# A change to a kernel

A Trainium2 kernel in Tile. Each change is traced through the code before it is run; then its result is given, and at the end why.

## The inputs

From the reference program:

~~~python
D_MODEL = 2048
BATCH = 1
SEQ = 512
DEPTH = 1
D_MIX = D_MODEL
D_SGU = D_MIX // 2
D_NA = D_MIX - D_SGU
SGU_CHUNK = 128
SGU_GROUP = 128
SGU_GROUPS = D_SGU // SGU_GROUP
NA_HEAD_DIM = 64
NA_HEADS = D_NA // NA_HEAD_DIM
GRID_W = 64
NA_KH_MAX = 8
NA_KW = 16
NA_QC = 16
NA_KC = NA_QC + NA_KW
IN_SPLITS = (D_SGU, 2 * D_SGU, 3 * D_SGU, 3 * D_SGU + D_NA, 3 * D_SGU + 2 * D_NA, 3 * D_SGU + 3 * D_NA)
D_IN = 3 * D_SGU + 4 * D_NA
DEEPNORM_ALPHA = (2 * DEPTH) ** 0.25
DEEPNORM_BETA = (8 * DEPTH) ** -0.25
ADA_SCALE = 0.1
LN_EPS = 1e-5
kernel_name = "hybrid_sgu_natten_deepnorm_adaln"
_first_inputs = setup_inputs
_narrow_inputs = setup_inputs
_drawn_inputs = setup_inputs
def setup_inputs(seed: int = 0) -> dict:
    key = jax.random.key(seed)
    ks = jax.random.split(key, 14)
    f32 = jnp.float32
    n = lambda k, s: jax.random.normal(k, s, f32)
    return {
        "x": n(ks[0], (BATCH, SEQ, D_MODEL)),
        "c": n(ks[1], (BATCH, D_MODEL)),
        "w_ada": n(ks[2], (DEPTH, D_MODEL, 3 * D_MODEL)) * (D_MODEL ** -0.5) * ADA_SCALE,
        "b_ada": n(ks[3], (DEPTH, 3 * D_MODEL)) * 0.01,
        "w_in": n(ks[4], (DEPTH, D_MODEL, D_IN)) * (D_MODEL ** -0.5),
        "sgu_norm_g": 1.0 + 0.02 * n(ks[5], (DEPTH, D_SGU)),
        "sgu_norm_b": 0.02 * n(ks[6], (DEPTH, D_SGU)),
        "w_spatial": n(ks[7], (DEPTH, SGU_GROUPS, SGU_CHUNK, SGU_CHUNK)) * (SGU_CHUNK ** -0.5),
        "b_spatial": 1.0 + 0.02 * n(ks[8], (DEPTH, SGU_GROUPS, SGU_CHUNK)),
        "rpb": 0.1 * n(ks[9], (DEPTH, NA_HEADS, 2 * NA_KH_MAX - 1, 2 * NA_KW - 1)),
        "w_out": n(ks[10], (DEPTH, D_MIX, D_MODEL)) * (D_MIX ** -0.5) * DEEPNORM_BETA,
        "ln_g": 1.0 + 0.02 * n(ks[11], (DEPTH, D_MODEL)),
        "ln_b": 0.02 * n(ks[12], (DEPTH, D_MODEL)),
    }
def setup_inputs(seed=0):
    import zlib
    import numpy as np
    out = dict(_first_inputs(seed))
    spreads = {}
    factors = {'b_ada': 8.0,
     'sgu_norm_g': 8.0,
     'sgu_norm_b': 8.0,
     'b_spatial': 8.0,
     'rpb': 8.0,
     'ln_g': 2.905,
     'ln_b': 2.906}
    for name, (base, spread) in spreads.items():
        noise = np.random.default_rng([zlib.crc32(name.encode()), seed]).standard_normal(out[name].shape)
        drawn = base * np.exp(spread * noise) if base else spread * noise
        out[name] = __import__('jax').numpy.asarray(drawn.astype(out[name].dtype))
    for name, factor in factors.items():
        out[name] = (out[name] * factor).astype(out[name].dtype)
    return out
def setup_inputs(seed=0):
    out = dict(_narrow_inputs(seed))
    wider = {'sgu_norm_g': 5.23,
     'sgu_norm_b': 5.03,
     'b_spatial': 5.85,
     'rpb': 4.42,
     'ln_g': 3.27,
     'ln_b': 3.27}
    for name, times in wider.items():
        mean = out[name].mean()
        out[name] = (mean + times * (out[name] - mean)).astype(out[name].dtype)
    return out
def setup_inputs(seed=0):
    import zlib
    import numpy as np
    out = dict(_drawn_inputs(seed))
    spreads = {}
    factors = {}
    for name, (base, spread) in spreads.items():
        noise = np.random.default_rng([zlib.crc32(name.encode()), seed]).standard_normal(out[name].shape)
        drawn = base * np.exp(spread * noise) if base else spread * noise
        out[name] = __import__('jax').numpy.asarray(drawn.astype(out[name].dtype))
    for name, factor in factors.items():
        out[name] = (out[name] * factor).astype(out[name].dtype)
    return out
~~~

## The kernel

This version passes the check below.

~~~python
from contextlib import ExitStack
import concourse.bass as bass
import concourse.tile as tile
from concourse import mybir
from concourse.masks import make_identity
from concourse._compat import with_exitstack
F32 = mybir.dt.float32
F32R = mybir.dt.float32r
AF = mybir.ActivationFunctionType
ALU = mybir.AluOpType
AX = mybir.AxisListType
PSUM = bass.MemoryType.PSUM
P = 128
D = 2048
T = 512
NK = D // P
NT = T // P
ALPHA = 2.0 ** 0.25
EPS = 1e-5
DH = 64
RPB_LEN = 512
COL_U, COL_V, COL_ZA = 0, 1024, 2048
COL_Q, COL_K, COL_VB, COL_ZB = 3072, 4096, 5120, 6144
RAW = 4
ADA = 6
AHEAD = 2
DEPTH = [2, 1, 3]
KGROUPS = [(k, 2) for k in range(0, NK, 2)]
POINTS = [0, 1, 2, 3, 4, 5, 6, 7, 10, 11, 12]
FIRST = [0, 0, 1, 2, 3, 4, 6, 6, 9, 9, 10]
LASTS = [0, 0, 1, 1, 1, 1, 1, 0, 1, 0]
PACE = (1.2, 3.2)
PACE_GATE = (1.6, 2)
SPLIT = [1280, 1280, 1280, 1536]
GRID = dict(r=8, c=16)
QUERIES = [(0, 192), (64, 320), (192, 448), (320, 512)]
SLOTS = [0, 192, 448, 704, 896]
def run(main, side, pace=1, start=0):
    for i, _ in enumerate(main):
        if i >= start:
            for _ in range(int((i - start + 1) / pace) - int((i - start) / pace)):
                next(side, None)
    for _ in side:
        pass
@with_exitstack
def hybrid_kernel(ctx: ExitStack, tc: tile.TileContext, x, c, w_ada, b_ada_cols, b_gate, w_in,
                  sgu_g, sgu_b, w_sp, b_sp, rpb, band_mask, w_out, ln_g, ln_b, out):
    nc = tc.nc
    pin = tc.keep_in_program_order
    const = ctx.enter_context(tc.tile_pool(name="const", bufs=1))
    wst = ctx.enter_context(tc.tile_pool(name="wst", bufs=3))
    ps_m = ctx.enter_context(tc.tile_pool(name="ps_m", bufs=4, space=PSUM))
    ps_x = ExitStack()
    rings = {"x": [ps_x.enter_context(tc.tile_pool(name="ps_x", bufs=4, space=PSUM))], "m": [ps_m]}
    turn = [0]
    def bank(ring="x"):
        turn[0] += ring == "m"
        pool = rings[ring][turn[0] % 5 == 0 if len(rings[ring]) > 1 else 0]
        return pool.tile([P, T], F32, name="ps" + ring, tag=ring)
    x_v = x.rearrange("(n p) d -> n p d", p=P)
    out_v = out.rearrange("(n p) d -> n p d", p=P)
    w_in_v = w_in.rearrange("(k p) n -> p k n", p=P)
    w_out_v = w_out.rearrange("(k p) n -> p k n", p=P)
    w_ada_v = w_ada.rearrange("(k p) n -> p k n", p=P)
    c_sb = const.tile([P, NK], F32, name="c_sb")
    nc.sync.dma_start(out=c_sb, in_=c)
    bada = const.tile([P, 2, NK], F32, name="bada")
    nc.scalar.dma_start(out=bada, in_=b_ada_cols.rearrange("p (s k) -> p s k", s=2))
    nc.vector.tensor_scalar(out=bada[:, 1, :], in0=bada[:, 1, :], scalar1=1.0, scalar2=None, op0=ALU.add)
    one = const.tile([P, 1], F32, name="one")
    nc.vector.memset(one, 1.0)
    mask = const.tile([P, 80], F32, name="mask")
    nc.scalar.dma_start(out=mask, in_=band_mask)
    nc.scalar.activation(out=c_sb, in_=c_sb, func=AF.Silu)
    ident = const.tile([P, P], F32, name="ident")
    make_identity(nc, ident)
    mhalf = const.tile([P, 16], F32, name="mhalf")
    nc.vector.memset(mhalf, -0.5)
    h_hi = const.tile([P, NK, T], F32R, name="h_hi")
    h_lo = const.tile([P, NK, T], F32R, name="h_lo")
    gate1 = const.tile([P, D], F32, name="gate1")
    def tok(t):
        return slice(t * P, (t + 1) * P)
    def rsqrt_var(var, n, rstd):
        t = wst.tile([P, n], F32, name="vareps", tag="vareps", bufs=2)
        nc.vector.tensor_scalar(out=t, in0=var, scalar1=EPS, scalar2=None, op0=ALU.add)
        nc.gpsimd.tensor_tensor(out=rstd, in0=t, in1=mhalf[:, :n], op=ALU.pow)
    plan = []
    loaded = []
    ready = []
    at = [0, 0]
    ada_before, ada_tiles, ada_load = [], [], [None]
    hold = [None]
    depth = [AHEAD + 1]
    def plan_group(src, pieces, ks, lo):
        for k0 in ks:
            plan.append((src, k0, pieces, lo))
    def gate_part(step):
        return step // 2, slice((step % 2) * 1024, (step % 2 + 1) * 1024)
    def pump():
        while True:
            w_room = at[0] < len(plan) and len(loaded) < RAW
            a_room = bool(ada_before) and len(ada_tiles) < ADA
            if a_room and (ada_before[0] <= at[0] or not w_room):
                ada_load[0](ada_tiles)
                ada_before.pop(0)
            elif w_room and (not ada_before or ada_before[0] > at[0]):
                load_w()
            else:
                return
    def load_w():
        what = plan[at[0]]
        at[0] += 1
        if isinstance(what, int):
            j, cs = gate_part(what)
            raw = wst.tile([P, 1024], F32, name="rawg", tag="raw", bufs=RAW)
            nc.sync.dma_start(out=raw, in_=w_ada_v[:, j, 2 * D + cs.start:2 * D + cs.stop])
        else:
            src, k0, pieces, _ = what
            raw = wst.tile([P, 1024], F32, name="raw", tag="raw", bufs=RAW)
            o = 0
            for c0, w in pieces:
                nc.sync.dma_start(out=raw[:, o:o + 2 * w].rearrange("p (k w) -> p k w", k=2), in_=src[:, k0:k0 + 2, c0:c0 + w])
                o += 2 * w
        loaded.append(raw)
    def split_w():
        pump()
        if not loaded:
            load_w()
        what = plan[at[1]]
        at[1] += 1
        raw = loaded.pop(0)
        if isinstance(what, int):
            j, cs = gate_part(what)
            nc.vector.scalar_tensor_tensor(out=gate1[:, cs], in0=raw, scalar=c_sb[:, j:j + 1], in1=gate1[:, cs],
                                           op0=ALU.mult, op1=ALU.add)
            return
        _, k0, pieces, lo = what
        shape = [P, 1024]
        if len(plan) - 6 < at[1] <= len(plan) - 2:
            hi = hold[0].tile(shape, F32R, name="khi", tag="khi", bufs=4)
            low = hold[0].tile(shape, F32R, name="klo", tag="klo", bufs=4)
        else:
            hi = wst.tile(shape, F32R, name="whi", tag="whi", bufs=AHEAD + 1)
            low = wst.tile(shape, F32R, name="wlo", tag="wlo", bufs=AHEAD + 1)
        nc.scalar.copy(out=hi, in_=raw)
        eng = nc.gpsimd if lo == "pool" else nc.vector
        eng.tensor_tensor(out=low, in0=raw, in1=hi.bitcast(F32), op=ALU.subtract)
        ready.append((hi, low, k0, [w for _, w in pieces]))
    def next_w():
        while at[1] < len(plan) and len(ready) < depth[0]:
            split_w()
        return ready.pop(0)
    def mm3(ps, wl, i, kl, chan_major, first, last, part=slice(0, T)):
        hi, lo, k0, widths = wl
        kk = k0 + kl
        col, o = i * P if chan_major else part.start, 0
        for w in widths:
            if col < w:
                break
            col, o = col - w, o + 2 * w
        cs = slice(o + kl * w + col, o + kl * w + (col + P if chan_major else part.stop))
        if chan_major:
            trip = ((hi[:, cs], h_hi[:, kk, :]), (hi[:, cs], h_lo[:, kk, :]), (lo[:, cs], h_hi[:, kk, :]))
        else:
            trip = ((h_hi[:, kk, tok(i)], hi[:, cs]), (h_hi[:, kk, tok(i)], lo[:, cs]), (h_lo[:, kk, tok(i)], hi[:, cs]))
        for j, (a, b) in enumerate(trip):
            nc.tensor.matmul(ps, lhsT=a, rhs=b, start=first and j == 0, stop=last and j == 2)
    def open_bank(ps):
        nc.tensor.matmul(ps, lhsT=zeros, rhs=zeros[:, 0:1].to_broadcast([1, T]), start=True, stop=False)
    def mm_vz(ps, wl, i, kl, first, last):
        if i >= 2:
            mm3(ps, wl, i, kl, True, first, last)
            return
        hi, lo, k0, (w, _) = wl
        cs = slice(kl * w, (kl + 1) * w)
        if first:
            open_bank(ps)
        for t in range(2):
            a_hi, a_lo = [h[:, k0 + kl, 2 * i + t:T:4] for h in (h_hi, h_lo)]
            for j, (a, b) in enumerate(((a_hi, hi), (a_hi, lo), (a_lo, hi))):
                nc.tensor.matmul(ps[:, t * w:(t + 1) * w], lhsT=a, rhs=b[:, cs], start=False, stop=last and t == 1 and j == 2)
    def project(kind, evac):
        pss = [bank("m") for _ in range(4)]
        for ch in range(8):
            wl = next_w()
            for i in range(4):
                for kl in range(2):
                    ends = ch + kl == 0, ch == 7 and kl == 1
                    if kind == "vz":
                        mm_vz(pss[i], wl, i, kl, *ends)
                    else:
                        mm3(pss[i], wl, i, kl, kind == "c", *ends)
                if ch == 7:
                    evac(i, pss[i])
                yield
    KQ = [[(COL_K + q * 256, 256), (COL_Q + q * 256, 256)] for q in range(4)]
    VZ = [[(COL_VB + q * 256, 256), (COL_ZB + q * 256, 256)] for q in range(4)]
    EVEN = list(range(0, NK, 2))
    for k in EVEN:
        quarters = [[(COL_V, 512)], [(COL_U, 512)], [(COL_ZA, 512)]]
        quarters.insert(3 if k else 0, VZ[0])
        for pieces in quarters:
            plan_group(w_in_v, pieces, [k], "pool")
    for q in range(4):
        if q:
            plan_group(w_in_v, VZ[q], EVEN, "dve")
        for k in EVEN:
            plan_group(w_in_v, KQ[q], [k], "pool" if k == 12 else "dve")
    first_gate = len(plan) - 48
    for step in range(32):
        plan.insert(first_gate + (step // 2) * 5 + 3 * (step % 2), step)
    for col in (COL_V, COL_U, COL_ZA):
        plan_group(w_in_v, [(col + 512, 512)], EVEN, "dve")
    for cg in range(4):
        plan_group(w_out_v, [(cg * 512, 512)], [8, 10, 12, 14, 0, 2, 4, 6], "dve")
    ya = ctx.enter_context(tc.tile_pool(name="ya", bufs=1))
    y_a0 = ya.tile([P, 4, T], F32, name="y_a0")
    y_a0 = [y_a0[:, i, :] for i in range(4)]
    mid = ExitStack()
    zero = mid.enter_context(tc.tile_pool(name="zero", bufs=1))
    zeros = zero.tile([1, P], F32R, name="zeros")
    nc.vector.memset(zeros.bitcast(F32), 0.0)
    spool = mid.enter_context(tc.tile_pool(name="spool", bufs=1))
    def room(i, dtype=F32):
        return spool.tile([P, 1024], dtype, name="s", tag=f"s{i}")
    def four(*rooms):
        return [t[:, i * T:(i + 1) * T] for t in map(room, rooms) for i in range(2)]
    acc_v = four(0, 1)
    acc_z = four(2, 3)
    accs = [(acc_v, False), (y_a0, True), (acc_z, True)]
    with tc.tile_pool(name="ph1", bufs=1) as ph1:
        ada_groups = [(0, 1), (1, 1)] + KGROUPS[1:]
        ada_plan = [(k0, nk, j0, 4 // nk) for k0, nk in ada_groups for j0 in range(0, NK, 4 // nk)]
        ada_at = [0]
        def load_ada(tiles):
            k0, nk, j0, step = ada_plan[ada_at[0]]
            ada_at[0] += 1
            w = nk * P
            wt = ph1.tile([P, step, 2, w], F32, name="wada", tag="ada", bufs=ADA)
            for s in range(2):
                nc.sync.dma_start(out=wt[:, :, s, :],
                                  in_=w_ada_v[:, j0:j0 + step, s * D + k0 * P:s * D + k0 * P + w])
            tiles.append(wt)
        ada_load[0] = load_ada
        for k0, nk in ada_groups:
            ada_before += [2 * k0] * (4 * nk)
        def ada_next():
            if not ada_tiles:
                pump()
            return ada_tiles.pop(0)
        modc = ph1.tile([P, 2, NK], F32, name="modc")
        xt = ph1.tile([P, NT, D], F32, name="xt")
        def ada_dve(k0, nk):
            w = nk * P
            step = 4 // nk
            part = [ph1.tile([P, 2, 2 * P], F32, name="acc_ada", tag="acc_ada", bufs=4)[:, :, :w] for _ in range(2)]
            for j0 in range(0, NK, step):
                wt = ada_next()
                for j in range(j0, j0 + step):
                    cj = c_sb[:, j:j + 1]
                    acc = part[j % 2]
                    if j < 2:
                        nc.vector.tensor_scalar(out=acc, in0=wt[:, j - j0], scalar1=cj, scalar2=None, op0=ALU.mult)
                    else:
                        nc.vector.scalar_tensor_tensor(out=acc, in0=wt[:, j - j0], scalar=cj, in1=acc, op0=ALU.mult, op1=ALU.add)
                pump()
                yield
            nc.vector.tensor_tensor(out=acc, in0=acc, in1=part[0], op=ALU.add)
            pc = bank()[:, :2 * nk].rearrange("p (s k) -> p s k", s=2)
            for s in range(2):
                for i in range(nk):
                    nc.tensor.matmul(pc[:, s, i:i + 1], lhsT=acc[:, s, i * P:(i + 1) * P], rhs=one, start=True, stop=True)
            nc.vector.tensor_tensor(out=modc[:, :, k0:k0 + nk], in0=pc, in1=bada[:, :, k0:k0 + nk], op=ALU.add)
            yield
        def make_h(kk, direct=False):
            xn = xt[:, :, kk * P:(kk + 1) * P]
            hf = ph1.tile([P, NT, P], F32, name="hf", tag="hf", bufs=2)
            h_hi_k, h_lo_k = [h[:, kk, :].rearrange("p (n k) -> p n k", n=NT) for h in (h_hi, h_lo)]
            sc, bi = modc[:, 1, kk:kk + 1], modc[:, 0, kk:kk + 1]
            if direct:
                nc.scalar.activation(out=h_hi_k, in_=xn, func=AF.Identity, scale=sc, bias=bi)
                pin(nc.vector.tensor_scalar(out=hf, in0=xn, scalar1=sc, scalar2=bi, op0=ALU.mult, op1=ALU.add))
            else:
                nc.scalar.activation(out=hf, in_=xn, func=AF.Identity, scale=sc, bias=bi)
                nc.scalar.copy(out=h_hi_k, in_=hf)
            nc.vector.tensor_tensor(out=h_lo_k, in0=hf, in1=h_hi_k.bitcast(F32), op=ALU.subtract)
        def prepare():
            for k0, nk in ada_groups:
                yield from ada_dve(k0, nk)
                for kk in range(k0, k0 + nk):
                    make_h(kk, k0 < 2)
                    yield
        prep = prepare()
        def advance(n):
            for _ in range(n):
                next(prep, None)
        mv = ph1.tile([P, NT, 2], F32, name="mv")
        rstd = ph1.tile([P, NT], F32, name="rstd")
        for n in range(NT):
            for i in range(0, D, 1024):
                nc.sync.dma_start(out=xt[:, n, i:i + 1024], in_=x_v[n][:, i:i + 1024])
        def first_norm(n):
            xn = xt[:, n, :]
            st = ph1.tile([P, 4, 6], F32, name="st", tag="st", bufs=2)
            for i in range(4):
                nc.vector.bn_stats(out=st[:, i, :], in_=xn[:, i * 512:(i + 1) * 512])
            nc.vector.bn_aggr(out=mv[:, n, :], in_=st)
            nc.gpsimd.tensor_scalar(out=mv[:, n, 0:1], in0=mv[:, n, 0:1], scalar1=-1.0, scalar2=0.0, op0=ALU.mult, op1=ALU.add)
            nc.gpsimd.tensor_scalar(out=rstd[:, n:n + 1], in0=mv[:, n, 1:2], scalar1=1.0, scalar2=EPS, op0=ALU.mult, op1=ALU.add)
            nc.gpsimd.tensor_tensor(out=rstd[:, n:n + 1], in0=rstd[:, n:n + 1], in1=mhalf[:, 0:1], op=ALU.pow)
            for q in range(4):
                cs = slice(q * T, (q + 1) * T)
                nc.gpsimd.tensor_scalar(out=xn[:, cs], in0=xn[:, cs], scalar1=mv[:, n, 0:1], scalar2=rstd[:, n:n + 1],
                                        op0=ALU.add, op1=ALU.mult)
                pt = bank().rearrange("p (i k) -> p i k", i=4)
                for i in range(4):
                    nc.tensor.transpose(pt[:, i, :], xn[:, q * T + i * P:q * T + (i + 1) * P], ident)
                nc.scalar.copy(out=xn[:, cs].rearrange("p (i k) -> p i k", i=4), in_=pt)
                yield
        for n in range(NT - 1):
            for _ in first_norm(n):
                pass
        lasts = first_norm(NT - 1)
        for what in LASTS:
            next(prep if what else lasts, None)
        depth[0] = 3
        while at[1] < 2:
            split_w()
        res = [bank("m") for _ in range(4)]
        def group(gi):
            for q in range(4):
                wl = next_w()
                for i in range(4):
                    ps = res[i] if q == 3 else bank()
                    for kl in range(2):
                        if q == 3:
                            mm_vz(ps, wl, i, kl, False, gi == len(KGROUPS) - 1 and kl == 1)
                        else:
                            mm3(ps, wl, i, kl, accs[q][1], kl == 0, kl == 1)
                    if q < 3:
                        acc = accs[q][0]
                        nc.vector.tensor_tensor(out=acc[i], in0=ps, in1=acc[i], op=ALU.add)
                    yield
        def first_group():
            wz, wv = next_w(), next_w()
            pv = [bank() for _ in range(3)]
            for i in range(4):
                mm_vz(res[i], wz, i, 0, True, False)
            for i in range(3):
                mm3(pv[i], wv, i, 0, False, True, False)
            advance(6)
            for i in range(4):
                mm_vz(res[i], wz, i, 1, False, False)
            yield
            for i in range(4):
                if i == 3:
                    pv.append(bank())
                    mm3(pv[i], wv, i, 0, False, True, False)
                mm3(pv[i], wv, i, 1, False, False, True)
                nc.scalar.copy(out=acc_v[i], in_=pv[i])
                yield
            for acc, cm in accs[1:]:
                wl = next_w()
                for i in range(4):
                    ps = bank()
                    for kl in range(2):
                        mm3(ps, wl, i, kl, cm, kl == 0, kl == 1)
                    nc.scalar.copy(out=acc[i], in_=ps)
                    yield
        for gi in range(len(KGROUPS)):
            if gi:
                depth[0] = DEPTH[min(gi, 2)] if gi < len(KGROUPS) - 1 else AHEAD + 1
            points = POINTS if gi else FIRST
            for i, _ in enumerate(group(gi) if gi else first_group()):
                advance(points.count(i))
    ps_x.close()
    rings["x"][0] = ctx.enter_context(tc.tile_pool(name="ps_x2", bufs=3, space=PSUM))
    rings["m"].append(ctx.enter_context(tc.tile_pool(name="ps_m5", bufs=1, space=PSUM)))
    nc.gpsimd.memset(gate1, 0.0)
    nc.scalar.dma_start(out=gate1[0:1, :], in_=b_gate)
    def sgu(half, v, y, gB, bB, wsT, bs, sv):
        hs = slice(half * 512, (half + 1) * 512)
        wsT, bs, sv = [t.rearrange("p (g q) -> p g q", g=4) for t in (wsT, bs, sv)]
        nc.scalar.dma_start(out=gB, in_=sgu_g[:, hs].to_broadcast([P, 512]))
        nc.scalar.dma_start(out=bB, in_=sgu_b[:, hs].to_broadcast([P, 512]))
        nc.scalar.dma_start(out=wsT, in_=w_sp[:, half * 4:(half + 1) * 4, :])
        nc.scalar.dma_start(out=bs, in_=b_sp[:, hs].rearrange("o (g p) -> o g p", g=4).to_broadcast([P, 4, P]))
        for n in range(4):
            mvs = wst.tile([P, 4, 2], F32, name="mvs", tag="mvs", bufs=2)
            rs = wst.tile([P, 4], F32, name="rss", tag="rss", bufs=2)
            st = wst.tile([P, 4, 6], F32, name="sts", tag="sts", bufs=2)
            for g in range(4):
                nc.vector.bn_stats(out=st[:, g, :], in_=v[n][:, tok(g)])
                nc.vector.bn_aggr(out=mvs[:, g, :], in_=st[:, g, :])
            rsqrt_var(mvs[:, :, 1], 4, rs)
            yield
            for g in range(4):
                nc.vector.tensor_scalar(out=v[n][:, tok(g)], in0=v[n][:, tok(g)], scalar1=mvs[:, g, 0:1],
                                        scalar2=rs[:, g:g + 1], op0=ALU.subtract, op1=ALU.mult)
            nc.gpsimd.tensor_tensor(out=v[n], in0=v[n], in1=gB, op=ALU.mult)
            nc.gpsimd.tensor_tensor(out=v[n], in0=v[n], in1=bB, op=ALU.add)
            yield
        yield
        for g in range(4):
            ps = bank()
            for n in range(4):
                nc.tensor.matmul(ps[:, tok(n)], lhsT=v[n][:, tok(g)], rhs=wsT[:, g, :], start=True, stop=True)
            nc.vector.tensor_tensor(out=sv, in0=ps.rearrange("p (n q) -> p n q", n=4),
                                    in1=bs[:, g:g + 1, :].to_broadcast([P, 4, P]), op=ALU.add)
            nc.vector.tensor_tensor(out=y[g], in0=sv.rearrange("p n q -> p (n q)"), in1=y[g], op=ALU.mult)
            yield
    yb = mid.enter_context(tc.tile_pool(name="yb", bufs=1))
    y_b = [[t[:, i, :] for i in range(4)] for t in [yb.tile([P, 4, T], F32, name=f"y_b{i}") for i in range(2)]]
    att_ctx = ExitStack()
    att = att_ctx.enter_context(tc.tile_pool(name="att", bufs=2))
    def evac_kq(kq):
        k2, klo, q2 = kq
        half = [slice(0, 64), slice(64, 128)]
        def f(i, ps):
            pr = i % 2
            for hd in range(2):
                own, other = half[hd], half[1 - hd]
                if i < 2:
                    pv = ps[own].rearrange("p (k t) -> p t k", t=4)
                    t = k2[:, 2 * pr + hd, :].rearrange("p (t k) -> p t k", t=4)
                    nc.scalar.copy(out=t[own], in_=pv)
                    nc.scalar.copy(out=t[other], in_=pv)
                    nc.vector.tensor_tensor(out=klo[own, pr, :].rearrange("p (t k) -> p t k", t=4), in0=pv,
                                            in1=t[own].bitcast(F32), op=ALU.subtract)
                else:
                    pv = ps[own].rearrange("p (r c t) -> p t c r", **GRID)
                    t = q2[:, 2 * pr + hd, :].rearrange("p (t c r) -> p t c r", **GRID)
                    nc.scalar.copy(out=t[own], in_=pv)
                    nc.vector.tensor_tensor(out=t[other], in0=pv, in1=t[own].bitcast(F32), op=ALU.subtract)
        return f
    def y_slot(qi, pr):
        return y_b[qi // 2][(qi % 2) * 2 + pr]
    def evac_vz(qi, vb):
        def f(i, ps):
            if i >= 2:
                nc.scalar.activation(out=y_slot(qi, i - 2).rearrange("p (t c r) -> p t c r", **GRID),
                                     in_=ps.rearrange("p (r c t) -> p t c r", **GRID), func=AF.Silu)
            else:
                nc.scalar.copy(out=vb[:, 2 * i:2 * i + 2, :], in_=ps.rearrange("p (t c) -> p t c", t=2))
        return f
    v_hi = att.tile([P, 4, 4, P], F32R, name="v_hi", bufs=1)
    v_lo = att.tile([P, 4, 4, 64], F32R, name="v_lo", bufs=1)
    nc.vector.memset(v_hi[:, :, :, 64:].bitcast(F32), 1.0)
    def attention(qi, kq, vb):
        k2, klo, q2 = kq
        def scores(pr, hd, s, top):
            h, rows = 2 * pr + hd, slice(64 * hd, 64 * hd + 64)
            tt = att.tile([P, 256], F32, name="tt", tag="tt")
            nc.scalar.dma_start(out=tt, in_=rpb[qi * 4 + h])
            bm = att.tile([P, 640], F32, name="bm", tag="bm", bufs=2)
            ttv = tt.rearrange("p (r j) -> p j r", r=8)
            for o, j0, n in ((0, 8, 24), (24, 0, 32), (56, 0, 24)):
                nc.gpsimd.tensor_tensor(out=bm[:, o * 8:(o + n) * 8].rearrange("p (j r) -> p j r", r=8), in0=ttv[:, j0:j0 + n],
                                        in1=mask[:, o:o + n].rearrange("p (j o) -> p j o", o=1).to_broadcast([P, n, 8]), op=ALU.add)
            yield
            for half in range(2):
                ps = bank()
                o = SLOTS[2 * half]
                for t in range(2 * half, 2 * half + 2):
                    po = ps[:, SLOTS[t] - o:SLOTS[t + 1] - o]
                    q, keys = slice(*QUERIES[t]), tok(t)
                    nc.tensor.matmul(po, lhsT=k2[:, h, keys], rhs=q2[:, h, q], start=True, stop=False)
                    nc.tensor.matmul(po, lhsT=klo[rows, pr, keys], rhs=q2[rows, h, q], start=False, stop=True)
                nc.vector.scalar_tensor_tensor(out=s[:, o:o + 448], in0=ps[:, :448], scalar=DH ** -0.5,
                                               in1=bm[:, 192 * half:192 * half + 448], op0=ALU.mult, op1=ALU.add)
                yield
            twice = s[:, 64:832].rearrange("p (i b k) -> p i b k", i=3, b=2)
            nc.vector.tensor_tensor(out=top[:, 64:448].rearrange("p (i k) -> p i k", i=3), in0=twice[:, :, 0], in1=twice[:, :, 1], op=ALU.max)
            nc.gpsimd.tensor_copy(out=ends(top), in_=ends(s))
            yield
        def ends(a):
            n = a.shape[-1] // 64
            return a.rearrange("p (i k) -> p i k", k=64)[:, 0:n:n - 1]
        def maxima(top, out):
            nc.vector.transpose(out, top)
            r = att.tile([P, 32], F32, name="r", tag="rr", bufs=1)
            nc.vector.tensor_reduce(out=r, in_=out.rearrange("p (b k) -> p b k", k=32), axis=AX.X, op=ALU.max)
            yield
            g = att.tile([32, 4, 32], F32, name="g", tag="g", bufs=1)
            for q in range(4):
                nc.vector.tensor_copy(out=g[:, q], in_=r[32 * q:32 * q + 32])
            m = att.tile([P, 32], F32, name="m", tag="m", bufs=1)
            nc.vector.tensor_reduce(out=m[0:32], in_=g.rearrange("p q b -> p b q"), axis=AX.X, op=ALU.max)
            for q in range(1, 4):
                nc.vector.tensor_copy(out=m[32 * q:32 * q + 32], in_=m[0:32])
            nc.scalar.copy(out=top.rearrange("p (b k) -> p b k", k=32), in_=m.rearrange("p (b o) -> p b o", o=1).to_broadcast([P, 32, 32]))
            yield
            yield
            nc.vector.transpose(out, top)
            yield
        def shift(s, m):
            twice = s[:, 64:832].rearrange("p (i b k) -> p i b k", i=3, b=2)
            mid = m[:, 64:448].rearrange("p (i o k) -> p i o k", i=3, o=1).to_broadcast([P, 3, 2, P])
            nc.gpsimd.tensor_tensor(out=twice, in0=twice, in1=mid, op=ALU.subtract)
            nc.gpsimd.tensor_tensor(out=ends(s), in0=ends(s), in1=ends(m), op=ALU.subtract)
        def values(pr, hd, hi, lo, sums):
            h = 2 * pr + hd
            ps = bank()
            open_bank(ps)
            for t in range(4):
                q, sl = slice(*QUERIES[t]), slice(SLOTS[t], SLOTS[t + 1])
                nc.tensor.matmul(ps[:, q], lhsT=v_hi[:, t, h, :], rhs=hi[:, sl], start=False, stop=False)
                nc.tensor.matmul(ps[0:64, q], lhsT=v_lo[:, t, h, :], rhs=hi[:, sl], start=False, stop=False)
                nc.tensor.matmul(ps[:, q], lhsT=v_hi[:, t, h, :], rhs=lo[:, sl], start=False, stop=t == 3)
            nc.vector.transpose(sums, ps[64:128])
            return ps
        vv = vb.rearrange("p t (h c) -> p t h c", h=4)
        nc.scalar.copy(out=v_hi[:, :, :, 0:64], in_=vv)
        nc.vector.tensor_tensor(out=v_lo, in0=vv, in1=v_hi[:, :, :, 0:64].bitcast(F32), op=ALU.subtract)
        for pr in range(2):
            last = qi == 3 and pr == 1
            sc = [room(0), att.tile([P, 1024], F32, name="s", tag="vb", bufs=1) if last else room(1)]
            sc = [t[:, :SLOTS[4]] for t in sc]
            x = att.tile([P, 2, 2 * T], F32, name="x", tag="hi", bufs=1)
            for hd in range(2):
                yield from scores(pr, hd, sc[hd], x[:, 0, hd * T:(hd + 1) * T])
            yield from maxima(x[:, 0], x[:, 1])
            for hd in range(2):
                shift(sc[hd], x[:, 1, hd * T:(hd + 1) * T])
                yield
            prob = []
            hi = att.tile([P, 2, 2 * T], F32R, name="hi", tag="hi", bufs=1)
            for hd, sh in enumerate(sc):
                hih, loh = hi[:, hd, :SLOTS[4]], room((2, 0 if last else 3)[hd], F32R)[:, :SLOTS[4]]
                prob.append((hih, loh))
                nc.scalar.activation(out=sh, in_=sh, func=AF.Exp)
                yield
                nc.scalar.copy(out=hih, in_=sh)
                yield
                nc.gpsimd.tensor_tensor(out=loh, in0=sh, in1=hih.bitcast(F32), op=ALU.subtract)
                yield
            yield
            yield
            w = att.tile([P, T], F32, name="w", tag="w", bufs=1)
            pss = []
            for hd in range(2):
                pss.append(values(pr, hd, *prob[hd], w[64 * hd:64 * hd + 64]))
                yield
            rec = att.tile([P, 16, 1], F32, name="rec", tag="r", bufs=1)
            nc.vector.reciprocal(out=rec, in_=w.rearrange("p (b k) -> p b k", k=32)[:, :, 0:1])
            wide = att.tile([P, T], F32, name="wide", tag="hi", bufs=1)
            nc.scalar.copy(out=wide.rearrange("p (b k) -> p b k", k=32), in_=rec.to_broadcast([P, 16, 32]))
            yield
            nc.vector.transpose(w, wide)
            for hd in range(2):
                wh = w[64 * hd:64 * hd + 64]
                nc.vector.tensor_tensor(out=wh, in0=pss[hd][0:64], in1=wh, op=ALU.mult)
            yield
            nc.gpsimd.tensor_tensor(out=y_slot(qi, pr), in0=w, in1=y_slot(qi, pr), op=ALU.mult)
            yield
    def kq_tile():
        return (att.tile([P, 4, T], F32R, name="k2", tag="k2", bufs=1), att.tile([P, 2, T], F32R, name="klo", tag="klo", bufs=1),
                att.tile([P, 4, T], F32R, name="q2", tag="q2", bufs=1))
    def vb_tile():
        return att.tile([P, 4, 256], F32, name="vb", tag="vb", bufs=1)
    vb = vb_tile()
    for i in range(4):
        evac_vz(0, vb)(i, res[i])
    def gating0():
        for n in range(4):
            nc.scalar.activation(out=acc_v[n], in_=acc_v[n], func=AF.Gelu)
        for n in range(4):
            nc.scalar.activation(out=y_a0[n], in_=y_a0[n], func=AF.Gelu)
        yield
        yield from sgu(0, acc_v, y_a0, *y_b[1], y_b[0][3])
        for n in range(4):
            nc.scalar.activation(out=acc_z[n], in_=acc_z[n], func=AF.Silu)
            nc.vector.tensor_tensor(out=y_a0[n], in0=y_a0[n], in1=acc_z[n], op=ALU.mult)
            yield
    kq = kq_tile()
    run(project("c", evac_kq(kq)), gating0())
    for qi in range(1, 4):
        side = attention(qi - 1, kq, vb)
        vb = vb_tile()
        def both():
            yield from project("vz", evac_vz(qi, vb))
            yield from project("c", evac_kq(next_kq))
        next_kq = kq = kq_tile()
        run(both(), side, *PACE)
    def gate_sum(pool):
        ones = pool.tile([P, P], F32R, name="ones")
        nc.vector.memset(ones.bitcast(F32), 1.0)
        for i in range(4):
            part = gate1[:, i * T:(i + 1) * T]
            hi, lo = [pool.tile([P, T], F32R, name=f"g{n}", tag=f"g{n}", bufs=2) for n in ("hi", "lo")]
            nc.scalar.copy(out=hi, in_=part)
            nc.vector.tensor_tensor(out=lo, in0=part, in1=hi.bitcast(F32), op=ALU.subtract)
            yield
            pg = bank()
            nc.tensor.matmul(pg, lhsT=ones, rhs=hi, start=True, stop=False)
            nc.tensor.matmul(pg, lhsT=ones, rhs=lo, start=False, stop=True)
            nc.vector.tensor_scalar(out=part, in0=pg, scalar1=1.0, scalar2=None, op0=ALU.add)
            yield
    last_att = attention(3, kq, vb)
    v1, y_a1 = [], []
    def gelu_to(tiles, rooms):
        def f(i, ps):
            if i % 2 == 0:
                tiles.extend(four(rooms[i // 2]))
            nc.scalar.activation(out=tiles[i], in_=ps, func=AF.Gelu)
        return f
    def last_two():
        yield from project("t", gelu_to(v1, (1, 3)))
        yield from project("c", gelu_to(y_a1, (0, 2)))
    run(last_two(), last_att, *PACE)
    att_ctx.close()
    with tc.tile_pool(name="sg1", bufs=1) as sg:
        gtiles = [sg.tile([P, 512], F32, name=f"sgp{i}") for i in range(5)]
        def gate_and_sgu():
            yield from sgu(1, v1, y_a1, *gtiles)
            yield from gate_sum(sg)
        def evac_za(i, ps):
            zt = sg.tile([P, T], F32, name="zt", tag="zt", bufs=2)
            nc.scalar.activation(out=zt, in_=ps, func=AF.Silu)
            nc.vector.tensor_tensor(out=y_a1[i], in0=y_a1[i], in1=zt, op=ALU.mult)
        run(project("c", evac_za), gate_and_sgu(), *PACE_GATE)
        for i, y in enumerate(y_b[0] + y_b[1] + y_a0 + y_a1):
            hi, lo = h_hi[:, i, :], h_lo[:, i, :]
            if i < 8:
                y = y.rearrange("p (t c r) -> p r c t", **GRID)
                hi, lo = [h.rearrange("p (r c t) -> p r c t", **GRID) for h in (hi, lo)]
            nc.scalar.copy(out=hi, in_=y)
            nc.vector.tensor_tensor(out=lo, in0=y, in1=hi.bitcast(F32), op=ALU.subtract)
    mid.close()
    with tc.tile_pool(name="ph3", bufs=1) as ph3:
        xr = ph3.tile([P, NT, D], F32, name="xr")
        for n in range(NT):
            nc.scalar.dma_start(out=xr[:, n, :], in_=x_v[n])
        gl = ph3.tile([P, D], F32, name="gl")
        bl = ph3.tile([P, D], F32, name="bl")
        nc.scalar.dma_start(out=gl, in_=ln_g.to_broadcast([P, D]))
        nc.scalar.dma_start(out=bl, in_=ln_b.to_broadcast([P, D]))
        st = ph3.tile([P, NT, 5, 6], F32, name="st3")
        mv = ph3.tile([P, NT, 2], F32, name="mv3")
        rs = ph3.tile([P, NT], F32, name="rs3")
        hold[0] = ph3
        def evac_o(t, c0, ps, n):
            cs = slice(c0, c0 + ps.shape[-1])
            tmp = ph3.tile([P, T], F32, name="tmpo", tag="tmpo", bufs=2)[:, :ps.shape[-1]]
            nc.vector.tensor_tensor(out=tmp, in0=ps, in1=gate1[:, cs], op=ALU.mult)
            nc.vector.scalar_tensor_tensor(out=xr[:, t, cs], in0=xr[:, t, cs], scalar=ALPHA, in1=tmp, op0=ALU.mult, op1=ALU.add)
            nc.vector.bn_stats(out=st[:, t, n, :], in_=xr[:, t, cs])
        def finish(t):
            nc.vector.bn_aggr(out=mv[:, t, :], in_=st[:, t, :5 if t == NT - 1 else 4])
            rsqrt_var(mv[:, t, 1:2], 1, rs[:, t:t + 1])
            nb = ph3.tile([P, 1], F32, name="nb", tag="nb", bufs=2)
            nc.vector.scalar_tensor_tensor(out=nb, in0=mv[:, t, 0:1], scalar=-1.0, in1=rs[:, t:t + 1], op0=ALU.mult, op1=ALU.mult)
            half = SPLIT[t] // 2
            cs = slice(2 * half, D)
            nc.scalar.activation(out=xr[:, t, cs], in_=xr[:, t, cs], func=AF.Identity, scale=rs[:, t:t + 1], bias=nb)
            nc.gpsimd.tensor_tensor(out=xr[:, t, cs], in0=xr[:, t, cs], in1=gl[:, cs], op=ALU.mult)
            nc.gpsimd.tensor_tensor(out=xr[:, t, cs], in0=xr[:, t, cs], in1=bl[:, cs], op=ALU.add)
            for i in range(2):
                ds = slice(i * half, (i + 1) * half)
                nc.vector.scalar_tensor_tensor(out=xr[:, t, ds], in0=xr[:, t, ds], scalar=mv[:, t, 0:1], in1=gl[:, ds],
                                               op0=ALU.subtract, op1=ALU.mult)
                nc.vector.scalar_tensor_tensor(out=xr[:, t, ds], in0=xr[:, t, ds], scalar=rs[:, t:t + 1], in1=bl[:, ds],
                                               op0=ALU.mult, op1=ALU.add)
                nc.sync.dma_start(out=out_v[t][:, ds], in_=xr[:, t, ds])
            nc.sync.dma_start(out=out_v[t][:, cs], in_=xr[:, t, cs])
        def out_w(ch):
            wl = next_w()
            return wl[:2] + (2 * ch,) + wl[3:]
        WHOLE, HALVES = [slice(0, T)], [slice(0, T // 2), slice(T // 2, T)]
        for cg in range(4):
            last = cg == 3
            parts = [HALVES if last and t == NT - 1 else WHOLE for t in range(NT)]
            pss = [[bank("m")[:, :p.stop - p.start] for p in parts[t]] for t in range(NT)]
            def products(t, i, wl, ch):
                for kl in range(2):
                    mm3(pss[t][i], wl, t, kl, False, ch + kl == 0, ch == 7 and kl == 1, parts[t][i])
            def evac(t, i):
                evac_o(t, cg * T + parts[t][i].start, pss[t][i], cg + i)
            early = 2 if last else 8
            for ch in range(early):
                wl = out_w(ch)
                for t in range(NT):
                    for i in range(len(parts[t])):
                        products(t, i, wl, ch)
                    if ch == 7:
                        evac(t, 0)
            if last:
                depth[0] = 5
                kept = [None] * 8
                for t in range(NT):
                    for i in range(len(parts[t])):
                        for ch in range(early, 8):
                            if kept[ch] is None:
                                kept[ch] = out_w(ch)
                            products(t, i, kept[ch], ch)
                        evac(t, i)
                    finish(t)
_INS = ["x", "c", "w_ada", "b_ada_cols", "b_gate", "w_in", "sgu_g", "sgu_b", "w_sp", "b_sp", "rpb", "band_mask", "w_out", "ln_g", "ln_b"]
def _band_mask(np):
    m = np.full((8, 16, 80), -1e30, np.float32)
    for c in range(16):
        for o, first, n, edge in ((0, 0, 24, range(8)), (24, -8, 32, ()), (56, -8, 24, range(8, 16))):
            for i in range(n):
                q = first + i
                if q in edge or -8 <= c - q <= 7:
                    m[:, c, o + i] = 0.0
    return m.reshape(128, 80)
def _layout(inputs):
    import numpy as np
    a = {k: np.asarray(v) for k, v in inputs.items()}
    b_ada = a["b_ada"].reshape(3, 2048)
    rp = np.zeros((16, RPB_LEN), np.float32)
    rp[:, 16:16 + 480].reshape(16, 15, 32)[:, :, :31] = a["rpb"].reshape(16, 15, 31)
    rp = rp[:, ::-1]
    win = np.stack([rp[:, 248 - 32 * r - c:504 - 32 * r - c] for r in range(8) for c in range(16)], axis=1)
    w_sp = a["w_spatial"].reshape(8, 2, 4, 16, 2, 4, 16).transpose(4, 6, 5, 0, 1, 3, 2)
    return {
        "x": a["x"].reshape(8, 4, 16, 2048).transpose(0, 2, 1, 3).reshape(512, 2048),
        "c": a["c"].reshape(16, 128).T,
        "w_ada": a["w_ada"].reshape(2048, 6144),
        "b_ada_cols": b_ada[:2].reshape(32, 128).T,
        "b_gate": b_ada[2:3],
        "w_in": a["w_in"].reshape(2048, 7168),
        "sgu_g": a["sgu_norm_g"].reshape(1, 1024),
        "sgu_b": a["sgu_norm_b"].reshape(1, 1024),
        "w_sp": w_sp.reshape(128, 8, 128),
        "b_sp": a["b_spatial"].reshape(8, 2, 4, 16).transpose(0, 1, 3, 2).reshape(1, 1024),
        "rpb": win,
        "band_mask": _band_mask(np),
        "w_out": a["w_out"].reshape(2048, 2048),
        "ln_g": a["ln_g"].reshape(1, 2048),
        "ln_b": a["ln_b"].reshape(1, 2048),
    }
def kernel(**inputs):
    import numpy as _np
    import concourse.bacc as _bacc
    from concourse.bass_utils import run_bass_kernel_spmd as _run
    nc = _bacc.Bacc("TRN2", target_bir_lowering=False, num_devices=1)
    laid = _layout(inputs)
    arrays, args = {}, []
    for name in _INS:
        a = _np.ascontiguousarray(laid[name])
        arrays[f"in_{name}_dram"] = a
        args.append(nc.dram_tensor(f"in_{name}_dram", a.shape, mybir.dt.from_np(a.dtype), kind="ExternalInput").ap())
    args.append(nc.dram_tensor("out_0_dram", (512, 2048), F32, kind="ExternalOutput").ap())
    with tile.TileContext(nc) as tc:
        hybrid_kernel(tc, *args)
    r = _run(nc, [arrays], core_ids=[0])
    out = r.results[0]["out_0_dram"].reshape(8, 16, 4, 2048).transpose(0, 2, 1, 3)
    return _np.ascontiguousarray(out).reshape(1, 512, 2048)
~~~

## The check

Each version is built for the chip and then run in the instruction-level simulator with its race detector on. The run must end, and the outputs must be finite and agree with the reference within bounds. A version can fail by a data race, a semaphore race, a deadlock, NaN or inf, wrong values, a read of memory that it has not written, or a refusal by the build. The simulator fills memory that was never written with NaN and refuses most reads of bytes that still belong to an earlier tile. Tile gives a tile its slot at its first write; tiles of one tag take their slots in the order in which the code first writes them, while other ready work may be reordered; a deadlock over slots is found when the kernel is built.

## Change 1, to the kernel above

~~~diff
--- before.py
+++ after.py
@@ -29,7 +29,7 @@
 POINTS = [0, 1, 2, 3, 4, 5, 6, 7, 10, 11, 12]
 FIRST = [0, 0, 1, 2, 3, 4, 6, 6, 9, 9, 10]
 LASTS = [0, 0, 1, 1, 1, 1, 1, 0, 1, 0]
-PACE = (1.2, 3.2)
+PACE = (1.25, 3.2)
 PACE_GATE = (1.6, 2)
 SPLIT = [1280, 1280, 1280, 1536]
 GRID = dict(r=8, c=16)
~~~

### Trace

1. One hunk. `PACE` goes from `(1.2, 3.2)` to `(1.25, 3.2)`. It feeds `run(both(), side, *PACE)` for qi = 1..3 and `run(last_two(), last_att, *PACE)`. Only the interleaving moves. Tags touched: `k2`, `klo`, `q2`, `vb`, rooms `s0`..`s3` (all bufs=1), and PSUM rings "x" and "m".

2. Side steps done after main index i ≥ 4: the sum telescopes to int((i−2.2)/pace) − int(0.8/pace), and the second term is 0 for both paces.
- i=4: 1 and 1.
- i=31: old 24; new int(23.04) = 23.
- i=63: old 50; new 48.
- Side step n runs after the first i ≥ 2.2 + 1.25n.

3. Numbering of the steps of `attention`.
- pr=0: `scores` hd0 1–4, hd1 5–8; `maxima` 9–12; `shift` 13–14; exp, copy, subtract 15–17 and 18–20; empty 21–22; `values` 23–24; `rec` 25; normalise 26; `y_slot` 27.
- pr=1 adds 27: scores 28–31 and 32–35; maxima 36–39; shift 40–41; exp, copy, subtract 42–44 and 45–47; empty 48–49; values 50–51; tail 52–54.

4. Main indices. Each `project` yields 32 times, and `evac(i)` runs at local index 28+i. The first projection evacuates at 28–31 and the second at 60–63, each before the side steps of that index.

5. `vb` in `both()`: the new `vb` is first written at i=28. The old one is read only by the `v_hi` copy and the `v_lo` subtract in step 1, now after i=4. That is far ahead.

6. `k2`, `klo`, `q2`: the new tiles are first written at i=60 and later. The old ones are last read in step 34, the second score half, after i ≥ 44.7, so i=45. The margin is 15 indices.

7. `y_slot`: `evac_vz(qi)` and `attention(qi−1)` use different slots. `y_slot(qi−1, ·)` was written in the previous run, so nothing changes here.

8. Can `last_two` claim a room too early? First projection, `gelu_to(v1, (1, 3))`.
- `room(1)` is written at i=28. Its earlier holder, `sc[1]` of pr=0, is last read in step 20, after i ≥ 27.2, so after i=28. The old pace gave 26.2, so i=27.
- The Gelu into the new `s1` tile is now written in the code before step 20, `tensor_tensor(out=loh, in0=sh, ...)`, which reads the old `s1`. The Gelu has to wait for that read.

9. What does step 20 need?
- It needs `hih` from step 19 (ScalarE, after i ≥ 25.95, so i=26, ahead of the Gelu).
- It needs a slot for `loh = room(3, F32R)`. The earlier `s3` holder is from `attention(2)` and is released after its values.
- v1's `room(3)` is first written at i=30, after step 20, so the `s3` tag order is kept.
- Step 20 runs on GpSimd and needs nothing from the Gelu. No cycle forms; the Gelu is only delayed.

10. v1's `room(3)` is written at i=30 and needs `loh` released by step 24, `values` hd1.
- Old: after i ≥ 31.0, so about 31 or 32. The passing order already has a new tile written in the code before the old tile's last reader.
- New: after i ≥ 32.2, so i=33. Main index 32 opens the second projection with four `bank("m")` tiles.

11. Does that close a cycle?
- Ring "m" has four slots in `ps_m` and one in `ps_m5`; every fifth turn goes to `ps_m5`.
- The first projection's `pss[2]` is held until the `s3` Gelu runs, and `pss[3]` likewise. Matmuls into new `pss[0]` (i=32) and `pss[1]` (i=33) precede step 24 in the code.
- With five slots, new `pss[0]` takes the spare slot or old `pss[0]`'s, and new `pss[1]` takes old `pss[0]`'s or `pss[1]`'s. Turn k shares with k−5, or among `ps_m` with the fourth earlier `ps_m` tile.
- Turn count: `res` is 1–4, the first project 5–8, six more 9–32, `last_two` 33–36 and 37–40.
- Turn 35, old `pss[2]`, is `ps_m5`. Turns 33, 34 and 36 are `ps_m`.
- Turn 37 takes turn 32's slot, which is free. Turn 38 takes turn 33's, freed by the i=28 Gelu, which depends only on step 20.
- Turn 39 is written at i=34, after step 24. No cycle.

12. Step 24 needs an "x" bank (3 slots); step 23 holds one and the score banks are drained. `w` was written by step 23. Nothing in it waits on the i=30 Gelu. The weight copies on ScalarE for chunks fetched at i=32 are prefetches, and chunk 0 was split earlier.

13. Second projection, `gelu_to(y_a1, (0, 2))`.
- `room(0)` is written at i=60. In the last pr, `sc[0]` is `room(0)`, and `loh` hd1 is another `room(0)`, first written at step 47.
- Old: after i ≥ 58.6, so i=59, before the Gelu.
- New: after i ≥ 60.95, so i=61, after the Gelu.
- One small correction on order: `room(...)` for that `loh` is called in step 45, but the slot comes at the first write, which is step 47. So y_a1's tile takes `s0` first, once `sc[0]` is released by step 44 (after i=58).

14. y_a1's `s0` tile is held through `sgu(1)` and the final split into `h_hi`. That same final loop reads `y_b[1]`, which needs step 54, hence step 51, hence `loh`, which waits for `s0`. The y_a1 readers taken alone do not read `y_b`. They do need pool `sg1`, opened after `att_ctx.close()`, and `evac_za` writes `zt` there. `sg1` occupies space released by `att`, whose tiles are freed only after steps 47–54. Also y_a1's `room(2)` at i=62 is harmless, since it only waits for step 50.

15. Forecast. The `s0` tag order flips at step 47: `loh` waits for y_a1's release, y_a1's readers wait for `sg1`, and `sg1` waits for the attention that `loh` blocks. The build is expected to report a deadlock over slots before any run.

Verdict before the run: it deadlocks (chance of passing: 6 in 100).

### Result

The version deadlocked.

~~~text
DeadlockException: Deadlock detected!
Tile s_5747 (needed by I-5771, InstTensorTensor from kernel.py::536) is waiting for a slot of tag 's0' of pool 'spool' (bufs=1); all of that tag's slots are held by s_5761.
Tile whi_6324 (needed by I-6326, InstTensorCopy from kernel.py::146) is waiting for a slot of tag 'whi' (without tag= or offset=, a tile's tag is its name) of pool 'wst' (bufs=3); all of that tag's slots are held by whi_6133, whi_6177, whi_6294.
Tile psm_6289 (needed by I-6304, InstMatmult from kernel.py::168) is waiting for a slot of tag 'm' of pool 'ps_m' (bufs=4); all of that tag's slots are held by psm_5835, psm_5836, psm_5837, psm_5838.
Tile raw_6352 (needed by I-6353, InstDMACopy from kernel.py::123) is waiting for a slot of tag 'raw' (without tag= or offset=, a tile's tag is its name) of pool 'wst' (bufs=4); all of that tag's slots are held by raw_6131, raw_6175, raw_6292, raw_6322.
If the tiles on a line above must be live at the same time, raise bufs= for their tag or give some of them another tag.
  line 747, in kernel: with tile.TileContext(nc) as tc:
~~~

## Trying a fix

Steps 13 to 15 found it: s_5747, awaited by I-5771, is the last `loh` of step 47; s_5761, holder of `s0`, is y_a1's tile. The `PACE` line moved step 47 from i=59 to 61. The last run needs it by 59, at pace 1.25, so its start moves.

~~~diff
--- before.py
+++ after.py
@@ -609,5 +609,5 @@
         yield from project("t", gelu_to(v1, (1, 3)))
         yield from project("c", gelu_to(y_a1, (0, 2)))
-    run(last_two(), last_att, *PACE)
+    run(last_two(), last_att, PACE[0], 1.2)
     att_ctx.close()
     with tc.tile_pool(name="sg1", bufs=1) as sg:
~~~

With start 1.2, step n follows the first i ≥ 0.2 + 1.25n. Step 47 lands at i=59, before the Gelu at 60; step 20 at 26 and step 24 at 31. Step 50 stays at 63 and step 51 after the end, as in the passing order. Step 1 moves to i=2, where its inputs are already written. No tile grows. The margin is one index, and a value fault behind the build stop remains possible but unlikely. Chance of passing: 91 in 100.

The patched version passed the check.

The run confirms that starting the last run's side steps at 1.2 removes the deadlock; the patched version was not run on a chip. It cures the fault for the check: step 47's first write comes before the Gelu at i=60 again. Pace 1.25 stays in all four runs; given up is the last run's later start, two indices. Another place would be that `loh`, in a tag of its own, but that needs more SBUF space than is left while `att` is open.

## Why change 1 failed

The rule that decides comes from the check: a slot is given at the first write, in code order within a tag. On `s0` (bufs=1) the tile written first must be able to reach its last reader without the other.

What protected these lines was a count. `run` has done int((i−2.2)/pace) side steps after index i. At i=59 that is int(56.8/1.2) = 47 with the old pace, exactly enough, and int(56.8/1.25) = 45 with the new one.

On a chip. The build stops while the instructions are being ordered, so no program exists and nothing reaches a chip.

The trace in hindsight. Step 13 decided it, and it holds: step 47 moves past the Gelu at i=60. Its remark that `room(...)` is called earlier than the first write agrees with the tile names, since the waiting tile has the lower number.

Step 14's "`sg1` occupies space released by `att`" rested on a placement that is not printed. The four held `ps_m` banks support it without naming it; they are likely those of the `project` with `evac_za`.

Step 7's "in the previous run" is wrong for qi=1: `y_slot(0, ·)` is written by `evac_vz(0, vb)(i, res[i])` before the first `run`. It is still written before `attention(0)` reads it, so the forecast is not touched.

The message lists no wait on `s1`, `s2` or `s3`. This agrees with steps 8–11 and with step 14's clearing of `room(2)`. In the patched version step 20 follows i=26, so it precedes the Gelu at i=28 again.

To carry over. When a pacing constant changes how two generators interleave, list every tag that both use, whatever its bufs, recompute the index of each tile's first write, and check whether the order flips. If it does, follow the new holder's last reader back to see whether it depends on the tile left waiting.
